# A change to a kernel

A Trainium2 kernel in raw Bass. Each change is traced through the code before it is run; then its result is given, and at the end why.

## The inputs

From the reference program:

~~~python
D_MODEL = 1024
BATCH = 1
SEQ = 1024
DEPTH = 1
DEC_BATCH = 1
DEC_SEQ = 512
PAST_LEN = 128
D_S5 = D_MODEL // 2
S5_GROUP = 16
S5_GROUPS = D_S5 // S5_GROUP
S5_STATE = 64
N_DIR = 2
D_CONV = D_MODEL // 2
CONV_WIDTH = 3
N_MEM = 256
XATTN_HEADS = 4
XATTN_HEAD_DIM = D_MODEL // XATTN_HEADS
D_FF = -(-8 * D_MODEL // (3 * 256)) * 256
N_GATES = 2
D_IN = D_S5 + 3 * D_CONV + N_GATES * D_MODEL
EPS = 1e-6
DT_MIN = 1e-3
DT_MAX = 1e-1
kernel_name = "hybrid_s5_shortconv_memxattn_encoder"
~~~

The reference program's inputs, by name, type and shape:

~~~text
x_prompt: float32 [1, 1024, 1024]
x_sample: float32 [1, 512, 1024]
mem_prompt: float32 [1, 256, 1024]
mem_sample: float32 [1, 256, 1024]
norm_mix_g: float32 [1, 1024]
w_in: float32 [1, 1024, 4096]
b_gate: float32 [1, 2048]
s5_a_re: float32 [1, 2, 32, 64]
s5_a_im: float32 [1, 2, 32, 64]
s5_log_dt: float32 [1, 2, 32]
s5_b_re: float32 [1, 2, 32, 64, 16]
s5_b_im: float32 [1, 2, 32, 64, 16]
s5_c_re: float32 [1, 2, 32, 16, 64]
s5_c_im: float32 [1, 2, 32, 16, 64]
s5_d: float32 [1, 512]
w_glu_a: float32 [1, 512, 1024]
w_glu_b: float32 [1, 512, 1024]
conv_w: float32 [1, 3, 512]
w_conv_out: float32 [1, 512, 1024]
w_o: float32 [1, 1024, 1024]
norm_xattn_g: float32 [1, 1024]
norm_mem_g: float32 [1, 1024]
w_q: float32 [1, 1024, 1024]
w_kv: float32 [1, 1024, 2048]
w_xo: float32 [1, 1024, 1024]
norm_ffn_g: float32 [1, 1024]
w_gate_up: float32 [1, 1024, 5632]
w_down: float32 [1, 2816, 1024]
norm_final_g: float32 [1024]
~~~

## The kernel

This version passes the check below. Parts that the changes do not touch are left out, as marked.

~~~python
import math
import concourse.bass as bass
from concourse import mybir
F32 = mybir.dt.float32
F32R = mybir.dt.float32r
I32 = mybir.dt.int32
ALU = mybir.AluOpType
ACT = mybir.ActivationFunctionType
AX = mybir.AxisListType
P = 128
D = 1024
KT = D // P
T_PROMPT, T_SAMPLE = 1024, 512
T = T_PROMPT + T_SAMPLE
BLK = 512
NB = T // BLK
# ... lines 17 to 19 left out
DH = 512
HT = DH // P
# ... lines 22 to 25 left out
GROUPS, GP, NS = 32, 16, 64
GD = 2 * GROUPS
C = 8
NC = T // C
NCP, NCS = T_PROMPT // C, T_SAMPLE // C
PAIRS = (NC + 4) // 2
SLOT_S = NCP + 2
LAGS = 2 * C - 1
NPOW = C + 1
SLOTW = 1024
RING = 6
STAGES = [("kv", 16, 1), ("u", 4, 3), ("conv", 12, 3), ("co", 4, 6), ("gate", 16, 3), ("glu", 8, 6),
          ("wo", 8, 3), ("q", 8, 3), ("xo", 16, 2)]
SLOT0, RES0 = {}, {}
_n = _q = 0
for _name, _slots, _per in STAGES:
    SLOT0[_name], RES0[_name] = _n, _q
# ... lines 43 to 46 left out
GRP, HB = T // 2, T // 4
RINGF, RAWS = 6, 3
G_STEPS = FT
G_ENTRIES, G_RAWS = 7 * FT + 4 * CHUNKS, 6 * CHUNKS
PAIR0 = 14
SIDE = 2
# ... lines 53 to 58 stand in the diff
PRODUCTS = ((0, B11), (1, T2), (0, B21), (1, T3), (2, T1), (3, T4), (2, B22))
LOG2E = 1.4426950408889634
LN2_HI, LN2_LO = 0.693359375, -2.12194440e-4
QUAD = 4
WROW = 20 * GP
SCAN_STEPS = NCP
ROUND = 12582912.0
TWO_PI = (6.28125, 0.0019350051879882812, 3.0199159819185e-07)
class Count:
# ... lines 68 to 74 left out
    def enter(self, i, each):
        self.base, self.each, self.raised = self.n, each, 0
        self.n = self.base + i * each
# ... lines 78 to 80 left out
def build(nc, io, scratch):
# ... lines 82 to 94 left out
    ident = keep("ident", [P])
# ... lines 96 to 104 left out
    s5d = keep("s5d", [GROUPS])
# ... lines 106 to 111 left out
    def at(name, kb, shape, dt=F32):
        assert w0 + kb * K + 4 * math.prod(shape) <= nc.sbuf_usable_end, name
        return nc.alloc_sbuf_tensor_at(name, [P] + shape, dt, offset=w0 + int(kb * K))
# ... lines 115 to 124 left out
    NT0 = at("NT0", 86, [BLK])
    PA = at("PA", 88, [16, GD])
    BX, BY, CX, CY, BBX, BBY = (at(n, 36 + 2 * i, [GROUPS, GP]) for i, n in
# ... lines 128 to 131 left out
    TB = at("TB", 76, [2, 4 * NPOW * GP])
    TC = at("TC", 80.5, [2, 4 * NPOW * GP])
    TX = at("TX", 85, [4 * NPOW * GP])
    UB = at("UB", 48, [2, C, NC])
    CIN = at("CIN", 0, [HT, 2, T], F32R)
    XC = at("XC", 48, [T + 1])
    Z = at("Z", 54.25, [T + 3])
    TT = at("TT", 60.5, [2, BLK])
    COS = at("COS", 73, [2, T])
    H = at("H", 0, [PAIRS, GD, 2])
# ... lines 142 to 155 stand in the diff
    COL = [at(f"COL{n}", kb, [T]) for n, kb in enumerate((0, 24))]
    SB = at("SB", 85, [T])
    HR = at("HR", 0, [KT, T])
    SQ2 = at("SQ2", 48, [2, T])
    ACC2 = at("ACC2", 82, [T])
    NT = at("NT", 88, [BLK])
# ... lines 162 to 164 left out
    VL = at("VL", 56, [2, 2, 4, P])
    PB = at("PB", 64, [2, 4, NMEM])
    PT = at("PT", 72, [2, 2, BLK])
    QL = at("QL", 80, [2, 2, BLK])
    def low(name, kb, shape, dt=F32):
# ... lines 170 to 176 stand in the diff
    AF = low("AF", 84, [2, 2, GRP], F32R)
    RINGS = (96, 104, 112, 100, 108, 116)
    EH = [low(f"EH{n}", kb, [BLK], F32R) for n, kb in enumerate(RINGS)]
    EL = [low(f"EL{n}", kb + 2, [BLK], F32R) for n, kb in enumerate(RINGS)]
    SW = [at(f"SW{n}", 48 + 2 * n, [BLK]) for n in range(4)]
# ... lines 182 to 187 left out
    FSQ = low("FSQ", 0, [2, KT, HB])
    FACC = low("FACC", 24, [2, HB])
    ON = [low(f"ON{g}", 48 * g, [2, KT, GRP], F32R) for g in range(2)]
    SQX = at("SQX", 72, [2, GRP])
    XT1, XT4, XB22 = (at(n, 75 + 6 * i, [HT, HB]) for i, n in enumerate(("XT1", "XT4", "XB22")))
# ... lines 193 to 195 left out
    XD = nc.dram_tensor("scratch_XD", (7, 2, P, HT, HB), F32).ap()
    U_d, CO_d, G_d, V_d, W_d, BB_d, L_d, M_d, Y_d, KV_d, Q_d = (
# ... lines 198 to 201 left out
    PS = [nc.alloc_psum_tensor(f"bank{i}", [P, BLK], F32) for i in range(8)]
    sem = {}
    def S(name):
        if name not in sem:
            sem[name] = nc.alloc_semaphore(name)
        return sem[name]
# ... lines 208 to 210 left out
    whi, wlo = S("weights_hi"), S("weights_lo")
    res, evac = S("results"), S("evacuated")
    def loop(eng, times):
        return eng.Fori(0, times)
    block = nc.Block()
    block.__enter__()
    def zcols(b):
        return slice(b * BLK + (b == 2), (b + 1) * BLK + (b == 2))
    def blk(b):
        return slice(b * BLK, (b + 1) * BLK)
    def bank(q):
        return PS[(q - RES0["u"]) % RING]
    def key_bank(n):
        return PS[n % 4]
    def states_of(g, slot, n, odd):
        pairs = slice((slot + 1 + odd) // 2, (slot + 1 + odd) // 2 + n // 2)
# ... lines 227 to 232 stand in the diff
        return PS[6 + b if j == XO_SLOTS - 1 else 2 * (j % 3) + b][:, 0:HB]
    def sums_bank(b):
        return PS[6 + b % 2]
    def gcol(g, b):
        return slice(g * GRP + b * HB, g * GRP + (b + 1) * HB)
    def acol(b):
        return slice(b * HB, (b + 1) * HB)
# ... lines 240 to 243 left out
    def operand(kind, rg, ru):
        gate, up = raw_tile(rg), raw_tile(ru)
        return (gate[:, 0:BLK], SW[1][:], gate[:, BLK:], SW[2][:], SW[0][:], up[:, BLK:], SW[3][:])[kind]
    def down_operand(m, rd):
        return RAW[(rd + m // 2) % RAWS][:, m % 2 * BLK:(m % 2 + 1) * BLK]
    def one(a, i):
        return a[:, i] if isinstance(i, int) else a[:, bass.ds(i, 1)].rearrange(
            {3: "p o a -> p (o a)", 4: "p o a b -> p (o a) b"}[len(a.shape)])
    def tile_of(a, i):
        return a[i] if isinstance(i, int) else a[bass.ds(i, 1)].rearrange("o p t -> p (o t)")
    @block.sync
    def _(sp):
        def weights(n, parity, i=0):
            if not (isinstance(i, int) and n + 2 * i < 2):
                sp.wait_ge(wlo, n - 1 + 2 * i)
# ... lines 259 to 270 left out
        sp.dma_start(s5d[0:GP, :], io["s5_d"]).then_inc(S("consts_in"), 16)
# ... lines 272 to 298 left out
        for j in range(4):
            weights(SLOT0["u"] + j + 2, j % 2)
            sp.wait_ge(evac, RES0["u"] + NB * (j + 1))
            sp.dma_start(U_d[j * P:(j + 1) * P], UB[:, j % 2]).then_inc(S(f"u_stored{j % 2}"), 16)
        with loop(nc.sync, 6) as i:
            for par in range(2):
                weights(SLOT0["conv"] + par + 2, par, i)
        u_rows = U_d.rearrange("(g p) s c -> p s g c", p=GP)
        def load_v(it, par):
            g = bass.ds(2 * it, 2)
            sp.dma_start(VN[:, par], V_d[:, g, :, :].rearrange("p g d c -> p (g d) c")).then_inc(S(f"s5a_in{par}"), 16)
        def load_w(it, par):
            g = bass.ds(2 * it, 2)
            sp.dma_start(WK[:, par].rearrange("p (g d) c -> p g d c", d=2),
                         W_d[:, g, :].rearrange("p g (d c) -> p g d c", d=2)[:, :, :, 0:P]
                         ).then_inc(S(f"s5a_in{par}"), 16)
            sp.dma_start(BBL[:, par].rearrange("p (d g) c -> p d g c", d=2),
# ... lines 316 to 328 stand in the diff
                sp.wait_ge(S("bb_stored"), 32)
                for par in range(2):
                    load_v(par, par)
                    load_w(par, par)
# ... lines 333 to 365 stand in the diff
                sp.wait_ge(S("gate_made"), 2 * NB * i + NB * (par + 1))
# ... lines 367 to 373 stand in the diff
            k, half = q // 2, q % 2
# ... lines 375 to 388 stand in the diff
                sp.wait_ge(S("merged_lo"), NB * (j - 1))
            for dst, src in ((COL[b][:], CO_d[j]), (G2L[:, b], G_d[KT + j]), (G1L[:, b], G_d[j])):
                sp.dma_start(dst, src).then_inc(S(f"glu_in{b}"), 16)
        glu_loads(0)
        for j in range(KT):
            weights(SLOT0["glu"] + j + 2, j % 2)
# ... lines 395 to 405 left out
        with loop(nc.sync, 3) as i:
# ... lines 407 to 423 left out
        for par in range(2):
# ... lines 425 to 433 left out
        for par in range(2):
# ... lines 435 to 442 left out
        def xo_weights(j):
            sp.wait_ge(wlo, SLOT0["xo"] + j - 1)
            sp.dma_start(WR[:, j % 2, :], io["W_all"][SLOT0["xo"] + j % KT]).then_inc(raw[j % 2], 16)
        def raw_load(r, slot, used):
            if used is not None:
                sp.wait_ge(S("entry_lo"), used)
            sp.dma_start(raw_tile(r)[:], io["W_all"][slot]).then_inc(S(f"raw{r % RAWS}"), 16)
# ... lines 450 to 461 left out
        for g in range(2):
# ... lines 463 to 477 left out
            if g == 0:
                raw_load(r + G_RAWS, FFN_W, n + G_ENTRIES - 5)
                raw_load(r + G_RAWS + 1, FFN_W + 1, n + G_ENTRIES - 2)
                for m in range(4, 7):
                    sp.wait_ge(S(f"staged_out{m % 3}"), staged_count(HT - 1, m))
# ... lines 483 to 497 left out
    def _(pool):
        step = Count(S("pool_step"))
        def then(ins):
            step.up(ins)
            pool.wait_ge(step.sem, step.n)
        def tt(out, a, b, op):
            then(nc.gpsimd.tensor_tensor(out, a, b, op))
# ... lines 505 to 507 left out
        for par in range(2):
# ... lines 509 to 532 left out
        for d in range(2):
# ... lines 534 to 553 left out
            with loop(nc.gpsimd, 4) as i:
                step.enter(i, 8)
                for par in range(2):
# ... lines 557 to 569 left out
                    nc.gpsimd.tensor_tensor(v, v, cut(TX, C), ALU.add).then_inc(S("tables_made"), 1)
                    pool.wait_ge(S("tables_made"), made + 1)
# ... lines 572 to 578 left out
                    nc.gpsimd.tensor_tensor(w, w, cut(TX, NPOW), ALU.add).then_inc(S("tables_made"), 1)
                    pool.wait_ge(S("tables_made"), made + 2)
# ... lines 581 to 596 left out
    def _(pe):
        def product(out, w, x, first, last, onto=False):
# ... lines 599 to 604 left out
        def xin(k, b):
            return XN[:, 0, k, blk(b)], XN[:, 1, k, blk(b)]
        def dense(q, i, each, par, tiles, ins):
            for r, (cols, b) in enumerate((t, b) for t in tiles for b in range(NB)):
                pe.wait_ge(evac, q + r - RING + 1 + each * i)
                for k, c in enumerate(cols):
                    last = product(bank(q + r)[:], wts(par, c), ins(k, b), k == 0, k == len(cols) - 1)
                last.then_inc(res, 1)
        def last_pair(name, norm):
            q = RES0[name] + NB * (KT - 2)
            pe.wait_ge(wlo, SLOT0[name] + KT - 1)
            dense(q, 0, 0, 0, K8, xin)
            q += NB
            pe.wait_ge(wlo, SLOT0[name] + KT)
# ... lines 619 to 627 left out
        def slots(name, times, tiles, ins, first=0):
            per = NB * len(tiles)
            with nc.tensor.Fori(first, times) as i:
                for par in range(2):
                    pe.wait_ge(wlo, SLOT0[name] + par + 1 + 2 * i)
                    dense(RES0[name] + per * par, i, 2 * per, par, tiles, ins)
        K8 = [list(range(KT))]
        K4 = [list(range(HT)), list(range(HT, 2 * HT))]
        def first_pair(name, ready, norm=None):
            q = RES0[name]
            pe.wait_ge(wlo, SLOT0[name] + 1)
            pe.wait_ge(evac, q - 4 if name == "u" else q + NB - RING)
            for k in range(KT):
                pe.wait_ge(*ready(k))
                for b in range(NB):
                    last = product(bank(q + b)[:], wts(0, k), xin(k, b), k == 0, k == KT - 1)
# ... lines 644 to 647 left out
            pe.wait_ge(wlo, SLOT0[name] + 2)
            q += NB
            for b in range(NB):
                pe.wait_ge(evac, q + b - RING + 1)
                for k in range(KT):
                    last = product(bank(q + b)[:], wts(1, k), xin(k, b), k == 0, k == KT - 1)
                last.then_inc(res, 1)
                if norm is not None and b == 0:
                    sums(norm, ACC2, range(2, NB))
        def first_half_pair(name, ready, ins):
            q = RES0[name]
# ... lines 659 to 666 stand in the diff
            pe.wait_ge(wlo, SLOT0[name] + 2)
            dense(q + 2 * NB, 0, 0, 1, K4, ins)
        def sums(norm, acc, blocks=range(NB)):
            if norm:
                pe.wait_ge(S("squares_added"), KT * norm)
            else:
                pe.wait_ge(S("x_acc"), KT)
            for b in blocks:
                if b == 2 and norm < 3:
                    pe.wait_ge(S("rms"), NB * norm + 1)
                nc.tensor.matmul(sums_bank(b)[:], ones[:], acc[:, blk(b)], start=True, stop=True
                                 ).then_inc(S("sums"), 1)
        def key(n):
            pe.wait_ge(wlo, n + 1)
# ... lines 681 to 687 left out
        def value(half, j):
            par = j % 2
            pe.wait_ge(wlo, KT + 4 * half + j + 1)
# ... lines 691 to 716 left out
        for b in range(NB):
            nc.tensor.matmul(PS[b][:], ones[:], ACC[:, blk(b)], start=True, stop=True).then_inc(S("sums"), 1)
        for j in range(1, 4):
            value(1, j)
        pe.wait_ge(S("rms"), NB)
        first_pair("u", lambda k: (S("x_lo"), k + 1))
# ... lines 723 to 732 stand in the diff
                pe.wait_ge(S(f"s5a_in{par}"), 48 * (i + 1))
                for j in range(4):
                    last = nc.tensor.transpose(PS[par][:, j * P:(j + 1) * P], VN[:, par, j, :], ident[:])
                last.then_inc(S("v_turned"), 1)
                if not isinstance(i, int):
                    pe.wait_ge(S("lags_staged"), it - 1)
                for g in range(2):
                    out = PS[6 + par][0:GP, g * LAGS * GP:(g + 1) * LAGS * GP]
                    bf, bb = BBL[:, par, g], BBL[:, par, 2 + g]
                    kf, kb = WK[:, par, 2 * g], WK[:, par, 2 * g + 1]
                    z = (C - 1) * GP
                    nc.tensor.matmul(out[:, z:z + GP], bb, kb[:, z:], start=True, stop=False)
                    nc.tensor.matmul(out[:, z:z + GP], bf, kf[:, 0:GP], start=False, stop=True)
                    nc.tensor.matmul(out[:, 0:z], bb, kb[:, 0:z], start=True, stop=True)
                    last = nc.tensor.matmul(out[:, z + GP:], bf, kf[:, GP:], start=True, stop=True)
                last.then_inc(S("lags"), 1)
                pe.wait_ge(S("v_staged"), it + 1)
# ... lines 750 to 755 stand in the diff
                                            u, start=True, stop=True)
                last.then_inc(S("states_fwd"), 1)
                for g in range(2):
                    u = one(U, 2 * it + g)
                    out = PS[4 + par][:, g * NC:(g + 1) * NC]
                    w = VT[:, par, (2 * g + 1) * P:(2 * g + 2) * P]
                    last = nc.tensor.matmul(out, w, u, start=True, stop=True)
                last.then_inc(S("states_bwd"), 1)
        s5a(0)
# ... lines 765 to 782 stand in the diff
                        o = out[:, c0:c0 + n]
                        h = H[:, slot // 2:(slot + n) // 2, d * GROUPS + QUAD * q + g, :]
                        last = nc.tensor.matmul((o[:, ::-1] if d else o).rearrange("p (s t) -> p s t", t=2),
                                                WO[q][:, g, d, :], h, start=False, stop=d == 0 and c0 > 0)
                if g % 2:
# ... lines 788 to 794 stand in the diff
        last_pair("wo", 1)
        first_pair("q", lambda k: (S("hn_lo"), k + 1), 1)
        slots("q", 4, K8, xin, first=1)
        pe.wait_ge(evac, RES0["xo"] - NB)
        def scores(n):
# ... lines 800 to 802 left out
            par, mem = n % 2, slice(b * BLK // T_PROMPT * NMEM, (b * BLK // T_PROMPT + 1) * NMEM)
# ... lines 804 to 847 left out
        for n in range(HEADS * NB):
# ... lines 849 to 851 left out
            else:
                if n == HEADS * NB - 2:
                    pe.wait_ge(wlo, SLOT0["xo"] + 1)
# ... lines 855 to 862 left out
        for j in range(1, XO_SLOTS):
# ... lines 864 to 869 left out
            pe.wait_ge(wlo, SLOT0["xo"] + j + 1)
# ... lines 871 to 879 left out
        def ffn_step(n, p, s, g, first=False, side=False):
# ... lines 881 to 968 left out
    def _(act):
        def copy(out, in_, scale=1.0):
            return nc.scalar.activation(out, in_, ACT.Copy, scale=scale)
        def hi(m, q, i=0, each=0, di=1):
# ... lines 973 to 975 left out
            copy(WHI[:, par, :], WR[:, par, :]).then_inc(whi, 1)
# ... lines 977 to 980 left out
        def roots(norm):
            for b in range(NB):
                act.wait_ge(S("sums"), NB * norm + b + 1)
                root(RB[:, blk(b)], sums_bank(b)[:]).then_inc(S("root"), 1)
# ... lines 985 to 988 left out
        def x_tile(k):
            act.wait_ge(S(f"x_in{k % 4}"), 16 * (k // 4 + 1))
            copy(XN[:, 0, k, :], XS[k % 4][:], gains[:, 0, k:k + 1]).then_inc(S("x_hi"), 1)
# ... lines 992 to 996 left out
        copy(WHI[:, 0, :], WR[:, 0, :]).then_inc(whi, 1)
        act.wait_ge(S("gains_in"), 16)
        for k in range(KT):
            if k % 2 == 0:
                act.wait_ge(S(f"mem_in{k // 2}"), 16)
            copy(MN[:, 0, k, :], MEM[:, k, :], gains[:, 1, k:k + 1]).then_inc(S("mem_hi"), 1)
        act.wait_ge(raw[1], 16)
        copy(WHI[:, 1, :], WR[:, 1, :]).then_inc(whi, 1)
# ... lines 1005 to 1015 left out
        for n in range(3, 2 * KT):
# ... lines 1017 to 1023 left out
            if n == KT + 5:
                for b in range(NB):
                    act.wait_ge(S("sums"), b + 1)
                    root(RB[:, blk(b)], PS[b][:]).then_inc(S("root"), 1)
# ... lines 1028 to 1031 left out
        with loop(nc.scalar, 2) as i:
            for par in range(2):
                act.wait_ge(S(f"kv_stored{par}"), 128 * i)
            for jj in range(2):
                j = 2 * i + jj
                for part in range(3):
# ... lines 1038 to 1044 left out
                    if part == 2:
                        if jj == 1:
                            act.wait_ge(S("tables_made"), 32 * i)
                        for b in range(NB):
                            n = NB * jj + b
                            act.wait_ge(S("cin"), n + 1 + 2 * NB * i)
                            apart()
                            copy(one(CIN, j)[:, 0, blk(b)], TT[:, n % 2, :]).then_inc(S("cin_hi"), 1)
# ... lines 1053 to 1055 left out
        def states_away(it, src, d, signal):
            src = src[:, 0:2 * NC].rearrange("p (g c) -> p g c", g=2)
            for slot, n, c in ((0, NCP, 0), (SLOT_S, NCS, NCP)):
                for odd in range(2):
                    dst = states_of(d * GROUPS + 2 * it, slot, n, odd)
                    copy(dst, src[:, :, c + odd:c + n:2]).then_inc(signal, 1)
        def s5a(i):
            for par in range(2):
                it = 2 * i + par
                act.wait_ge(S("v_turned"), it + 1)
                if not isinstance(i, int):
                    act.wait_ge(S("states_bwd"), it - 1)
                copy(VT[:, par, :], PS[par][:]).then_inc(S("v_staged"), 1)
                act.wait_ge(S("states_fwd"), it + 1)
                apart()
                states_away(it, PS[2 + par], 0, S("h_fwd"))
# ... lines 1072 to 1075 left out
        def gate(i):
            for par in range(2):
                hi_pair("gate", i, NB, par)
                act.wait_ge(S("gate_stored"), 32 * i + 16 * par)
                copy(bcol[:, par:par + 1], bgate[:, bass.ds(2 * i + par, 1)]).then_inc(S("bias"), 1)
                act.wait_ge(S("bias"), 2 * i + par + 1)
                for b in range(NB):
                    n = NB * par + b
                    act.wait_ge(evac, RES0["gate"] + n + 1 + 2 * NB * i)
                    nc.scalar.activation(GS[:, blk(b)], TG[:, n % 2, :], ACT.Sigmoid, bias=bcol[:, par:par + 1]
                                         ).then_inc(S("gate_made"), 1)
        for par in range(2):
            act.wait_ge(S(f"lags_stored{par}"), 128)
        with loop(nc.scalar, 8) as i:
            gate(i)
        def y_split(k):
            act.wait_ge(S(f"y_in{k}"), 128)
            if k == 1:
                act.wait_ge(S("gate_stored"), 16 * 2 * KT)
            copy(y_part(0, k).rearrange("p (c t) -> p c t", t=C), YL[:, k].rearrange("p t c -> p c t")
# ... lines 1096 to 1109 stand in the diff
                hi_pair("glu", i, 6, par)
                for b in range(NB):
                    act.wait_ge(evac, RES0["glu"] + 6 * par + b + 1 + 12 * i)
                    nc.scalar.activation(SB[:, blk(b)], SB[:, blk(b)], ACT.Sigmoid).then_inc(S("glu_gate"), 1)
                if isinstance(i, int) and par:
                    act.wait_ge(res, RES0["glu"] + 6 * KT)
                for b in range(NB):
                    act.wait_ge(S("merged"), NB * par + b + 1 + 2 * NB * i)
                    apart()
                    copy(one(XN[:, 0], j)[:, blk(b)], SB[:, blk(b)]).then_inc(S("merged_hi"), 1)
        with loop(nc.scalar, 3) as i:
            glu(i)
        glu(3)
# ... lines 1123 to 1144 left out
        def split_residual(name, norm):
            gain = gains[:, norm + 1, :]
            for k in range(KT):
# ... lines 1148 to 1152 left out
                copy(XN[:, 0, k, :], HR[:, k, :], gain[:, k:k + 1]).then_inc(S("hn_hi"), 1)
# ... lines 1154 to 1175 left out
        for n in range(HEADS * NB):
# ... lines 1177 to 1184 left out
            copy(PT[:, n % 2, 1, :], PS[5][:]).then_inc(S("pt_staged"), 1)
# ... lines 1186 to 1192 left out
        def entry_hi(n, p, src):
            copy(EH[p][:], src).then_inc(S("entry_hi"), 1)
# ... lines 1195 to 1205 left out
        def act_hi(s, kk, b):
            act.wait_ge(S("acts"), 2 * s + b + 1)
            copy(AF[:, 0, kk, acol(b)], (UP1, UP2)[b][:]).then_inc(S("act_hi"), 1)
        def ffn_step(n, p, s, odd, rg, ru, follow, rd, ng, nu, i, fresh=False, side=None, roots=None, close=False):
            for j in range(7):
# ... lines 1211 to 1215 left out
                if j == 0:
                    if not (isinstance(s, int) and s == 0):
                        act.wait_ge(S("summed"), 5 * s - 3)
                    copy(S1T[:], PS[0][:, 0:HB]).then_inc(S("first_kept"), 1)
# ... lines 1220 to 1253 left out
        def staged_hi(a, m, f, made):
# ... lines 1255 to 1259 left out
            copy(SH[m % 3][:], SF[f][:]).then_inc(S("staged_hi"), 1)
# ... lines 1261 to 1273 left out
        def x_hi(j):
            act.wait_ge(S("x_made"), (1, 6, 7, 5, 3, 8, 4)[j])
            copy(XH[j][:], (XF[0], XF[1], XF[2], XF[3], XT1, XT4, XB22)[j][:]).then_inc(S("x_high"), 1)
        def side_square(g, k):
            if g and k == 0:
                for m in range(4, 7):
                    act.wait_ge(S(f"staged_out{m % 3}"), staged_count(HT - 1, m))
# ... lines 1281 to 1291 left out
        for j in range(XO_SLOTS):
# ... lines 1293 to 1305 left out
            if j == 14:
                x_hi(2)
                x_hi(3)
                act.wait_ge(wlo, SLOT0["xo"] + XO_SLOTS - 1)
                next_hi(0, 0, 0, 0, 0, 1, 0)
            if j == 15:
# ... lines 1312 to 1314 left out
                act.wait_ge(wlo, SLOT0["xo"] + XO_SLOTS)
# ... lines 1316 to 1355 left out
    def _(dve):
        step = Count(S("vector_step"))
        def then(ins):
            step.up(ins)
            dve.wait_ge(step.sem, step.n)
        V = nc.vector
        def tt(out, a, b, op):
            then(V.tensor_tensor(out, a, b, op))
# ... lines 1364 to 1366 left out
        def lo(m, di_i=0):
            par = m % 2
            dve.wait_ge(whi, m + 1 + di_i)
            V.tensor_tensor(WLO[:, par, :], WR[:, par, :], WHI[:, par, :].bitcast(F32), ALU.subtract
                            ).then_inc(wlo, 1)
# ... lines 1372 to 1379 left out
        def reciprocals(norm):
            for b in range(NB):
                dve.wait_ge(S("root"), NB * norm + b + 1)
                newton(RB[:, blk(b)], sums_bank(b)[:], NT if norm else NT0).then_inc(S("rms"), 1)
# ... lines 1384 to 1441 left out
        def mem_sum(k):
            dve.wait_ge(S("mem_sq"), k + 1)
            if k:
                dve.wait_ge(S("mem_acc"), k)
                V.tensor_tensor(MACC[:], MACC[:], MSQ[:, k % 2, :], ALU.add).then_inc(S("mem_acc"), 1)
# ... lines 1447 to 1453 left out
        def values_out(half):
            for m in range(M2 // P):
                n = KT + 4 * half + m
                dve.wait_ge(res, KT + 4 * (half + 1))
                if half:
                    dve.wait_ge(S(f"kv_stored{n % 2}"), 16 * (KT // 2 + 2))
                V.tensor_scalar(VVS[:, m, :], PS[4 * half + m][:], rcol[:, m:m + 1], None, ALU.mult).then_inc(evac, 1)
        def x_tile(k):
# ... lines 1462 to 1466 left out
            if k:
                dve.wait_ge(S("x_acc"), k)
                V.tensor_tensor(ACC[:], ACC[:], SQ[:, k % 2, :], ALU.add).then_inc(S("x_acc"), 1)
# ... lines 1470 to 1493 left out
        for n in range(3, 2 * KT):
# ... lines 1495 to 1512 left out
            if n == KT + 6:
                for b in range(NB):
                    dve.wait_ge(S("root"), b + 1)
                    newton(RB[:, blk(b)], PS[b][:], NT0).then_inc(S("rms"), 1)
# ... lines 1517 to 1521 left out
        for par in range(2):
            dve.wait_ge(S(f"kv_stored{par}"), 128)
        for j in range(4):
            lo(SLOT0["u"] + j + 1)
            if j >= 2:
                dve.wait_ge(S(f"u_stored{j % 2}"), 16)
            for b in range(NB):
                src = take(RES0["u"] + NB * j + b)
                V.tensor_tensor(UB[:, j % 2, :, b * 64:(b + 1) * 64].rearrange("p s c -> p c s"),
                                src.rearrange("p (c s) -> p c s", s=C),
                                RB[:, blk(b)].rearrange("p (c s) -> p c s", s=C), ALU.mult).then_inc(evac, 1)
        for par in range(2):
            dve.wait_ge(S(f"u_stored{par}"), 32)
        for col in (0, T_PROMPT + 1, T + 2):
            step.up(V.memset(Z[:, col:col + 1], 0.0))
        dve.wait_ge(step.sem, step.n)
        with loop(V, 2) as i:
            step.enter(i, 2)
            for jj in range(2):
# ... lines 1541 to 1558 left out
                for w, z in ((0, 0), (2, 2)):
                    then(V.scalar_tensor_tensor(out=XC[:], in0=Z[:, z:z + T + 1], scalar=tap[:, w:w + 1],
                                                in1=XC[:], op0=ALU.mult, op1=ALU.add)) if w == 0 else \
                        V.scalar_tensor_tensor(out=XC[:], in0=Z[:, z:z + T + 1], scalar=tap[:, w:w + 1],
                                               in1=XC[:], op0=ALU.mult, op1=ALU.add).then_inc(S("conv"), 1)
                dve.wait_ge(S("conv"), jj + 1 + 2 * i)
                def cin_lo(b):
                    n = NB * jj + b
                    dve.wait_ge(S("cin_hi"), n + 1 + 2 * NB * i)
                    rest(one(CIN, j)[:, 1, blk(b)], TT[:, n % 2, :], one(CIN, j)[:, 0, blk(b)]
                         ).then_inc(S("cin_lo"), 1)
                for b in range(NB):
                    n = NB * jj + b
                    src = take(q + 6 + b, i, each)
                    if b == 2:
                        dve.wait_ge(S("cin_lo"), n - 1 + 2 * NB * i)
                    V.tensor_tensor(TT[:, n % 2, :], src, RB[:, blk(b)], ALU.mult
                                    ).then_inc(evac, 1)
                    dve.wait_ge(evac, q + 7 + b + each * i)
                    V.tensor_tensor(TT[:, n % 2, :], TT[:, n % 2, :], XC[:, zcols(b)], ALU.mult
                                    ).then_inc(S("cin"), 1)
                    if b:
                        cin_lo(b - 1)
                cin_lo(NB - 1)
            step.leave(2)
        def conv_out(i):
            for par in range(2):
                lo(SLOT0["co"] + par + 1, 2 * i)
                for e in range(2):
                    dve.wait_ge(S(f"co_stored{e}"), 32 * i + 16 * par)
                    for b in range(NB):
                        V.tensor_copy(COS[:, e, blk(b)], take(RES0["co"] + 6 * par + 3 * e + b, i, 12)
                                      ).then_inc(evac, 1)
        dve.wait_ge(S("tables_made"), 32)
        for par in range(2):
# ... lines 1594 to 1605 stand in the diff
                dve.wait_ge(S("lags"), it + 1)
# ... lines 1607 to 1614 stand in the diff
                    for odd in range(2):
# ... lines 1616 to 1622 stand in the diff
        dve.wait_ge(S("h_bwd"), 64)
        scan = Count(S("scan"))
        def advance(pair, step, both):
            def seqs(s, p0=0, p1=P):
                a = H[p0:p1, bass.ds(pair + s // 2, SLOT_S // 2 + 1 if both else 1), :, s % 2]
                return a[:, ::SLOT_S // 2, :] if both else a
            n = 2 if both else 1
            def wide(a, p0=0, p1=P):
                return a[p0:p1].unsqueeze(1).to_broadcast([p1 - p0, n, GD])
            half = P // 2
            nxt = seqs(step + 1)
            scan.up(V.tensor_tensor(S1[:, 0:n, :], seqs(step), wide(LR), ALU.mult))
            real = scan.n
            scan.up(V.tensor_tensor(S2[0:half, 0:n, :], seqs(step, half, P), wide(LI, half, P), ALU.mult))
            scan.up(V.tensor_tensor(S2[half:P, 0:n, :], seqs(step, 0, half), wide(LI, 0, half), ALU.mult))
            dve.wait_ge(scan.sem, real)
            scan.up(V.tensor_tensor(nxt, nxt, S1[:, 0:n, :], ALU.add))
            dve.wait_ge(scan.sem, scan.n)
            scan.up(V.tensor_tensor(nxt, nxt, S2[:, 0:n, :], ALU.add))
            dve.wait_ge(scan.sem, scan.n)
        def gates(i, both, pair, steps):
            for par in range(2):
                lo(SLOT0["gate"] + par + 1, 2 * i)
                for b in range(NB):
                    n = NB * par + b
                    src = take(RES0["gate"] + n, i, 2 * NB)
                    if both != "first" or n >= 2:
                        dve.wait_ge(S("gate_made"), n - 1 + 2 * NB * i)
                    V.tensor_tensor(TG[:, n % 2, :], src, RB[:, blk(b)], ALU.mult).then_inc(evac, 1)
                for s in range(steps[par]):
                    advance(pair, steps[0] * par + s, both is not False)
        gates(0, "first", 0, (8, 8))
        with V.Fori(1, 4) as i:
            scan.enter(i - 1, 80)
            gates(i, True, 8 * i, (8, 8))
            scan.leave(3)
        with V.Fori(4, 7) as i:
            scan.enter(i - 4, 90)
            gates(i, False, 9 * i - 4, (9, 9))
# ... lines 1662 to 1673 stand in the diff
                q = RES0["glu"] + 6 * par
                lo(SLOT0["glu"] + par + 1, 2 * i)
                dve.wait_ge(S("merged_lo"), NB * par + 2 * NB * i)
                for b in range(NB):
                    V.tensor_copy(SB[:, blk(b)], take(q + b, i, 12)).then_inc(evac, 1)
                def merged_lo(b):
                    n = NB * par + b
                    dve.wait_ge(S("merged_hi"), n + 1 + 2 * NB * i)
                    rest(one(XN[:, 1], j)[:, blk(b)], SB[:, blk(b)], one(XN[:, 0], j)[:, blk(b)]
                         ).then_inc(S("merged_lo"), 1)
                for b in range(NB):
# ... lines 1685 to 1687 left out
                    V.tensor_tensor(SB[:, blk(b)], src, SB[:, blk(b)], ALU.mult).then_inc(evac, 1)
                    dve.wait_ge(evac, q + NB + b + 1 + 12 * i)
                    dve.wait_ge(S(f"glu_in{par}"), 48 * (i + 1))
                    tt(SB[:, blk(b)], SB[:, blk(b)], G1L[:, par, blk(b)], ALU.mult)
                    dve.wait_ge(S("gated_conv"), j + 1)
                    V.tensor_tensor(SB[:, blk(b)], SB[:, blk(b)], G2L[:, par, blk(b)], ALU.add
# ... lines 1694 to 1702 left out
        def add_squares(norm, k, sq):
            dve.wait_ge(S("squares"), KT * (norm - 1) + k + 1)
            dve.wait_ge(S("squares_added"), KT * (norm - 1) + k)
            V.tensor_tensor(ACC2[:], ACC2[:], sq, ALU.add).then_inc(S("squares_added"), 1)
        def residual(name, norm, first):
            def pair(i):
                for par in range(2):
# ... lines 1710 to 1713 left out
                    for b in range(NB):
                        src = take(RES0[name] + NB * par + b, i, 2 * NB)
                        h = one(HR, j)[:, blk(b)]
                        V.tensor_tensor(h, src, XR[:, par, blk(b)] if first else h, ALU.add).then_inc(evac, 1)
# ... lines 1718 to 1723 left out
            def last(j):
                for b in range(NB):
# ... lines 1726 to 1729 left out
                    V.tensor_tensor(h, src, XR[:, j % 2, blk(b)] if first else h, ALU.add).then_inc(evac, 1)
# ... lines 1731 to 1762 left out
        def maxima(n):
            par = n % 2
            for half in range(2):
                dve.wait_ge(S("scores"), 2 * n + half + 1)
# ... lines 1767 to 1799 left out
        def entry_lo(n, p, src):
            dve.wait_ge(S("entry_hi"), n + 1)
            V.tensor_tensor(EL[p][:], src, EH[p][:].bitcast(F32), ALU.subtract).then_inc(S("entry_lo"), 1)
        def combine_two(s, rg, ru, i):
            gate, up = raw_tile(rg), raw_tile(ru)
            dve.wait_ge(S(f"raw{ru % RAWS}"), raw_count(ru, i))
            V.tensor_tensor(SW[0][:], up[:, 0:BLK], up[:, BLK:], ALU.add).then_inc(S("combined"), 1)
            dve.wait_ge(S(f"raw{rg % RAWS}"), raw_count(rg, i))
            dve.wait_ge(S("combined"), 4 * s + 1)
            V.tensor_tensor(SW[1][:], SW[0][:], gate[:, 0:BLK], ALU.subtract).then_inc(S("combined"), 1)
        def combine_rest(s, rg, ru):
            gate, up = raw_tile(rg), raw_tile(ru)
            V.tensor_tensor(SW[2][:], gate[:, 0:BLK], up[:, 0:BLK], ALU.subtract).then_inc(S("combined"), 1)
            dve.wait_ge(S("combined"), 4 * s + 2)
            V.tensor_tensor(SW[3][:], gate[:, BLK:], SW[1][:], ALU.subtract).then_inc(S("combined"), 1)
        def next_lo(kind, n, p, s, rg, ru, i):
            entry_lo(n, p, operand(kind, rg, ru))
        def with_first(out, bk, kept, made, j, s):
            dve.wait_ge(S("products"), 7 * s + j + 1)
            dve.wait_ge(*made)
            V.tensor_tensor(out[:], PS[bk][:, 0:HB], kept[:], ALU.add).then_inc(S("summed"), 1)
        def gated(s, b):
            dve.wait_ge(S("silu"), 2 * s + b + 1)
            dve.wait_ge(S("summed"), 5 * s + (4, 3)[b])
            up, gate = (UP1, UP2)[b], (SG1, SG2)[b]
            V.tensor_tensor(up[:], up[:], gate[:], ALU.mult).then_inc(S("acts"), 1)
# ... lines 1826 to 1885 left out
        def down_add(d, g, m):
            for r in range(4):
                dve.wait_ge(S("down_made"), 16 * d + 4 * m + r + 1)
                h = HR[:, 2 * m + r // 2, gcol(g, r % 2)]
                V.tensor_tensor(h, PS[4 + r][:, 0:HB], h, ALU.add).then_inc(S("down_added"), 1)
        def last_add(d, b, k):
            dve.wait_ge(S("down_made"), 16 * d + 8 * b + k + 1)
            h = HR[:, k, gcol(d // CHUNKS, b)]
            V.tensor_tensor(h, PS[2 + (8 * b + k + 2) % RING][:, 0:HB], h, ALU.add).then_inc(S("down_added"), 1)
# ... lines 1895 to 1918 left out
        def side_add(g, k):
            dve.wait_ge(S("side_squares"), KT * g + k + 1)
            if k:
                dve.wait_ge(S("side_added"), KT * g + k)
                V.tensor_tensor(FA[:], FA[:], FS[:], ALU.add).then_inc(S("side_added"), 1)
# ... lines 1924 to 1980 left out
        for j in range(XO_SLOTS):
            if 0 < j < XO_SLOTS - 1:
                lo(SLOT0["xo"] + j + 1)
            if 1 <= j <= KT:
                dve.wait_ge(S("squares"), KT + j)
                dve.wait_ge(S("squares_added"), KT + j - 1)
                V.tensor_tensor(FA[:], FA[:], SQX[:, (j - 1) % 2, :], ALU.add).then_inc(S("squares_added"), 1)
# ... lines 1988 to 2020 left out
            for b in range(2):
                dve.wait_ge(res, RES0["xo"] + 2 * j + b + 1)
                h = HR[:, j % KT, gcol(j // KT, b)]
                V.tensor_tensor(h, xo_bank(j, b), h, ALU.add).then_inc(evac, 1)
# ... lines 2025 to 2056 left out
        def final_add(b, k):
            dve.wait_ge(S("final_squares"), KT * b + k + 1)
            if k:
                dve.wait_ge(S("final_added"), 7 * b + k)
                V.tensor_tensor(FACC[:, b, :], FACC[:, b, :], FSQ[:, b, k, :], ALU.add).then_inc(S("final_added"), 1)
# ... lines 2062 to 2081 left out
def kernel(**inputs):
# ... lines 2083 to 2094 left out
    co = tiles(a["w_conv_out"][0]).reshape(4, 2, P, 512).transpose(0, 2, 1, 3).reshape(4, P, SLOTW)
    glu = np.concatenate([tiles(a["w_glu_b"][0]), tiles(a["w_glu_a"][0])], 2)
# ... lines 2097 to 2113 left out
    half = np.where(np.arange(P) < P // 2, -1.0, 1.0)
# ... lines 2115 to 2144 left out
~~~

## The check

Each version is built for the chip and then run in the instruction-level simulator with its race detector on. The run must end, and the outputs must be finite and agree with the reference within bounds. A version can fail by a data race, a semaphore race, a deadlock, NaN or inf, wrong values, a read of memory that it has not written, or a refusal by the build. The simulator fills memory that was never written with NaN and refuses most reads of bytes that still belong to an earlier tile.

## Change 1, to the kernel above

~~~diff
--- before.py
+++ after.py
@@ -53,6 +53,7 @@
 STAGE0 = SIDE
 FFN_W = SLOT0["xo"] + KT
 XO_SLOTS = 2 * KT
+Y_SPLITS = (GROUPS // 4, 3 * GROUPS // 8, GROUPS // 2 - 1)
 B11, T2, B21, T3, T1, T4, B22 = range(7)
 STAGED = (T1, B11, T3, B22, T2, B21, T4)
 OPIECES = (((0, 0, BLK, 0),), ((0, BLK, GRP, 0), (1, 0, 2 * BLK - GRP, GRP - BLK)), ((1, 2 * BLK - GRP, GRP, 0),))
@@ -142,14 +143,13 @@
     U = at("U", 49, [GROUPS, NC])
     VT = at("VT", 73, [2, 4 * P])
     LL = at("LL", 79, [2, 2, LAGS * GP])
-    DM = at("DM", 83, [GROUPS, GP])
     VN = at("VN", 85, [2, 4, P])
     WK = at("WK", 89, [2, 4, P])
     BBL = at("BBL", 93, [2, 4, GP])
     S1, S2 = at("S1", 91, [2, GD]), at("S2", 92, [2, GD])
     TG = at("TG", 73, [2, BLK])
     GS = at("GS", 77, [T])
-    WO, ML = [at("WO0", 83, [QUAD, 2, P])], [at("ML0", 87, [QUAD, P])]
+    WO, ML = [at("WO0", 83, [QUAD, 2, P])], [at(f"ML{q}", 87 + 2 * q, [QUAD, P]) for q in range(2)]
     YHL = at("YHL", 0, [2, HT, T], F32R)
     YH1 = at("YH1", 73, [2, T], F32R)
     G1L, G2L = at("G1L", 48, [2, T]), at("G2L", 60, [2, T])
@@ -170,7 +170,7 @@
         return nc.alloc_sbuf_tensor_at(name, [P] + shape, dt, offset=base + int(kb * K))
     YL = low("YL", 0, [HT, C, NC])
     WO += [low(f"WO{q}", 42 + 6 * q, [QUAD, 2, P]) for q in range(1, GROUPS // QUAD)]
-    ML += [low(f"ML{q}", 46 + 6 * q, [QUAD, P]) for q in range(1, GROUPS // QUAD)]
+    ML += [low(f"ML{q}", 46 + 6 * q, [QUAD, P]) for q in range(2, GROUPS // QUAD)]
     XH = [low(f"XH{n}", 12 * n, [HT, HB], F32R) for n in range(7)]
     XL = [low(f"XL{n}", 12 * n + 6, [HT, HB], F32R) for n in range(7)]
     XF = [low(f"XF{n}", 12 * n + 6, [HT, HB]) for n in range(7)]
@@ -227,6 +227,10 @@
         return H[:, pairs, bass.ds(g, 2), 1 - odd].rearrange("p s g -> p g s")
     def y_part(low, k):
         return YHL[:, low, k] if k > 1 else YH1[:, low] if k else XN[:, low, KT - 1]
+    def y_block(a, b):
+        return a[:, blk(b)].rearrange("p (c t) -> p c t", t=C)
+    def yl_block(b):
+        return YL[:, HT - 1, :, b * BLK // C:(b + 1) * BLK // C].rearrange("p t c -> p c t")
     def s5b_in(q):
         return S(f"s5b_in{q // 2 + 1 if q > 1 else q}")
     def xo_bank(j, b):
@@ -316,13 +320,6 @@
                          BB_d[:, :, g, :].rearrange("d p g c -> p d g c")).then_inc(S(f"s5a_in{par}"), 16)
         for j in range(4):
             weights(SLOT0["co"] + j + 2, j % 2)
-            if j == 0:
-                sp.wait_ge(S("cin_lo"), NB * HT)
-                sp.wait_ge(S("tables_made"), 32)
-                for par in range(2):
-                    sp.wait_ge(S(f"u_stored{par}"), 32)
-                for s in range(C):
-                    sp.dma_start(U[GP * s:GP * (s + 1)], u_rows[:, s]).then_inc(S("u_in"), 16)
             if j == 2:
                 for par in range(2):
                     sp.wait_ge(S(f"tables_stored{par}"), 2 * 4 * 32)
@@ -333,33 +330,48 @@
             for e in range(2):
                 sp.wait_ge(evac, RES0["co"] + 6 * j + 3 * (e + 1))
                 sp.dma_start(CO_d[2 * j + e], COS[:, e, :]).then_inc(S(f"co_stored{e}"), 16)
-        def s5a(i, last=False):
+            if j == 0:
+                sp.wait_ge(S("cin_lo"), NB * HT)
+                sp.wait_ge(S("tables_made"), 32)
+                for par in range(2):
+                    sp.wait_ge(S(f"u_stored{par}"), 32)
+            if j < 2:
+                for s in range(4 * j, 4 * j + 4):
+                    sp.dma_start(U[GP * s:GP * (s + 1)], u_rows[:, s]).then_inc(S("u_in"), 16)
+        def s5a_loads(it, par):
+            sp.wait_ge(S("v_turned"), it + 1)
+            load_v(it + 2, par)
+            sp.wait_ge(S("lags"), it + 1)
+            load_w(it + 2, par)
+        def store_lags(it, par):
+            sp.wait_ge(S("lags_staged"), it + 1)
+            sp.dma_start(L_d[:, bass.ds(2 * it, 2), :], LL[0:GP, par].rearrange("p a b -> p a b")
+                         ).then_inc(S(f"lags_stored{par}"), 16)
+        for par in range(2):
+            s5a_loads(par, par)
+        for par in range(2):
+            store_lags(par, par)
+        with nc.sync.Fori(1, 7) as i:
             for par in range(2):
-                it = 2 * i + par
-                if not last:
-                    sp.wait_ge(S("v_turned"), it + 1)
-                    load_v(it + 2, par)
-                    sp.wait_ge(S("lags"), it + 1)
-                    load_w(it + 2, par)
-                sp.wait_ge(S("lags_staged"), it + 1)
-                sp.dma_start(L_d[:, bass.ds(2 * it, 2), :], LL[0:GP, par].rearrange("p a b -> p a b")
-                             ).then_inc(S(f"lags_stored{par}"), 16)
-        with loop(nc.sync, 7) as i:
-            s5a(i)
-        s5a(7, last=True)
+                s5a_loads(2 * i + par, par)
+                store_lags(2 * i + par, par)
+        for par in range(2):
+            store_lags(14 + par, par)
         for par in range(2):
             sp.wait_ge(S(f"lags_stored{par}"), 8 * 16)
         for s in range(C):
             sp.dma_start(M_d[GP * s:GP * (s + 1)],
                          L_d[:, :, (C - 1 - s) * GP:(C - 1 - s) * GP + P]).then_inc(S("m_stored"), 16)
-        def s5b_loads(q):
-            g = slice(QUAD * q, QUAD * (q + 1))
-            sp.dma_start(WO[q][:].rearrange("p g d c -> p g (d c)"), W_d[:, g, GP:GP + 2 * P]
-                         ).then_inc(s5b_in(q), 16)
-            sp.dma_start(ML[q][:], M_d[:, g, :]).then_inc(s5b_in(q), 16)
+        def load_wo(q):
+            sp.dma_start(WO[q][:].rearrange("p g d c -> p g (d c)"),
+                         W_d[:, QUAD * q:QUAD * (q + 1), GP:GP + 2 * P]).then_inc(s5b_in(q), 16)
+        def load_ml(q):
+            sp.dma_start(ML[q][:], M_d[:, QUAD * q:QUAD * (q + 1), :]).then_inc(s5b_in(q), 16)
         sp.wait_ge(S("m_stored"), 128)
         sp.wait_ge(S("states_bwd"), 16)
-        s5b_loads(0)
+        load_wo(0)
+        for q in range(2):
+            load_ml(q)
         with loop(nc.sync, 8) as i:
             for par in range(2):
                 weights(SLOT0["gate"] + par + 2, par, i)
@@ -367,7 +379,9 @@
                 sp.dma_start(tile_of(G_d, 2 * i + par), GS[:]).then_inc(S("gate_stored"), 16)
         sp.wait_ge(res, RES0["glu"])
         for q in range(1, GROUPS // QUAD):
-            s5b_loads(q)
+            load_wo(q)
+            if q > 1:
+                load_ml(q)
         sp.wait_ge(S("gate_stored"), 16 * 2 * KT)
         y_rows = Y_d.rearrange("(t p) g c -> g p t c", p=GP)
         def load_y(q):
@@ -375,14 +389,8 @@
             sp.wait_ge(S(f"y_stored{k}"), 16 * (half + 1))
             for g in range(4 * half, 4 * half + 4):
                 sp.dma_start(YL[GP * g:GP * (g + 1), k], y_rows[8 * k + g]).then_inc(S(f"y_in{k}"), 16)
-        quads = GROUPS // QUAD
-        for q in range(quads):
-            if q:
-                load_y(q - 1)
-            sp.wait_ge(S("y_made"), 2 * (q + 1))
-            g = slice(QUAD * q, QUAD * (q + 1))
-            sp.dma_start(Y_d[:, g, :], U[:, g, :]).then_inc(S(f"y_stored{q // 2}"), 16)
-        load_y(quads - 1)
+        for q in range(GROUPS // QUAD):
+            load_y(q)
         def glu_loads(j):
             b = j % 2
             if j >= 2:
@@ -659,8 +667,13 @@
             pe.wait_ge(wlo, SLOT0[name] + 1)
             pe.wait_ge(evac, q)
             for k in range(HT):
-                pe.wait_ge(*ready(k))
+                if k < HT - 1:
+                    pe.wait_ge(*ready(k, NB - 1 if name == "co" else 0))
                 for n in range(2 * NB):
+                    if k == HT - 1 and n < NB:
+                        pe.wait_ge(*ready(k, n))
+                    if k == 0 and name == "glu" and n == 4:
+                        pe.wait_ge(S("y_made"), GROUPS // 2)
                     last = product(bank(q + n)[:], wts(0, n // NB * HT + k), ins(k, n % NB), k == 0, k == HT - 1)
                     if k == HT - 1:
                         last.then_inc(res, 1)
@@ -723,10 +736,9 @@
         slots("u", 2, K8, xin, first=1)
         slots("conv", 6, K8, xin)
         cin = lambda k, b: (CIN[:, k, 0, blk(b)], CIN[:, k, 1, blk(b)])
-        first_half_pair("co", lambda k: (S("cin_lo"), NB * (k + 1)), cin)
+        first_half_pair("co", lambda k, b: (S("cin_lo"), NB * k + 1 + b), cin)
         slots("co", 2, K4, cin, first=1)
-        pe.wait_ge(evac, RES0["gate"])
-        pe.wait_ge(S("u_in"), 128)
+        pe.wait_ge(evac, RES0["gate"] - 5)
         def s5a(i):
             for par in range(2):
                 it = 2 * i + par
@@ -750,6 +762,9 @@
                 if not isinstance(i, int):
                     pe.wait_ge(S("h_fwd"), 4 * (it - 1))
                     pe.wait_ge(S("h_bwd"), 4 * (it - 1))
+                elif par == 0:
+                    pe.wait_ge(S("u_in"), 128)
+                    pe.wait_ge(evac, RES0["gate"])
                 for g in range(2):
                     u = one(U, 2 * it + g)
                     last = nc.tensor.matmul(PS[2 + par][:, g * NC:(g + 1) * NC], VT[:, par, 2 * g * P:(2 * g + 1) * P],
@@ -765,18 +780,24 @@
         with nc.tensor.Fori(1, 8) as i:
             s5a(i)
         pe.wait_ge(S("v_staged"), 16)
+        pe.wait_ge(S("h_fwd"), 60)
+        pe.wait_ge(wlo, SLOT0["gate"] + 1)
+        dense(RES0["gate"], 0, 0, 0, K8, xin)
         pe.wait_ge(S("h_fwd"), 64)
         pe.wait_ge(S("h_bwd"), 64)
-        slots("gate", 8, K8, xin)
-        pe.wait_ge(evac, RES0["glu"])
+        pe.wait_ge(wlo, SLOT0["gate"] + 2)
+        dense(RES0["gate"] + NB, 0, 0, 1, K8, xin)
+        slots("gate", 8, K8, xin, first=1)
         pe.wait_ge(S("scan"), SCAN_STEPS * 5)
         for q in range(GROUPS // QUAD):
             pe.wait_ge(s5b_in(q), 64 if q > 1 else 32)
             for g in range(QUAD):
                 it = 2 * q + g // 2
+                if g % 2 == 0 and it == 2:
+                    pe.wait_ge(evac, RES0["glu"])
                 if g % 2 == 0 and it >= 4:
                     pe.wait_ge(S("y_made"), it - 3)
-                out = PS[4 + it % 4][:, g % 2 * NC:(g % 2 + 1) * NC]
+                out = PS[4 + (it + 2) % 4][:, g % 2 * NC:(g % 2 + 1) * NC]
                 nc.tensor.matmul(out, ML[q][:, g, :], U[:, QUAD * q + g, :], start=True, stop=False)
                 for d in (1, 0):
                     for c0, n, slot in ((0, NCP, 0), (NCP, NCS, SLOT_S)):
@@ -788,7 +809,7 @@
                     last.then_inc(S("s5_out"), 1)
         yin = lambda k, b: (y_part(0, k)[:, blk(b)], y_part(1, k)[:, blk(b)])
         pe.wait_ge(S("y_made"), GROUPS // 2 - 2)
-        first_half_pair("glu", lambda k: (S("y_lo"), k + 1), yin)
+        first_half_pair("glu", lambda k, b: (S("y_lo"), k + 1 + b), yin)
         slots("glu", 4, K4, yin, first=1)
         first_pair("wo", lambda k: (S("merged_lo"), NB * (k + 1)))
         slots("wo", 3, K8, xin, first=1)
@@ -1096,14 +1117,17 @@
                  ).then_inc(S("y_hi"), 1)
         for it in range(GROUPS // 2):
             act.wait_ge(S("s5_out"), it + 1)
-            nc.scalar.activation(U[:, 2 * it:2 * it + 2, :], PS[4 + it % 4][:, 0:2 * NC].rearrange(
+            nc.scalar.activation(U[:, 2 * it:2 * it + 2, :], PS[4 + (it + 2) % 4][:, 0:2 * NC].rearrange(
                 "p (g c) -> p g c", g=2), ACT.Gelu_apprx_tanh).then_inc(S("y_made"), 1)
-            if it == GROUPS // 4:
-                y_split(0)
-            if it == 3 * GROUPS // 8:
-                y_split(1)
-        for k in range(2, HT):
-            y_split(k)
+            if it % 2:
+                act.wait_ge(S("y_made"), it + 1)
+                g = slice(QUAD * (it // 2), QUAD * (it // 2 + 1))
+                act.dma_start(Y_d[:, g, :], U[:, g, :]).then_inc(S(f"y_stored{it // 4}"), 16)
+            if it in Y_SPLITS:
+                y_split(Y_SPLITS.index(it))
+        act.wait_ge(S(f"y_in{HT - 1}"), 128)
+        for b in range(NB):
+            copy(y_block(y_part(0, HT - 1), b), yl_block(b)).then_inc(S("y_hi"), 1)
         def glu(i):
             for par in range(2):
                 j = 2 * i + par
@@ -1594,12 +1618,10 @@
             dve.wait_ge(S(f"tables_stored{par}"), 2 * 4 * 32)
         with loop(V, 2) as i:
             conv_out(i)
+        for slot in (0, SLOT_S):
+            then(V.memset(H[:, slot // 2, :, 0], 0.0))
         for e in range(2):
             dve.wait_ge(S(f"co_stored{e}"), 64)
-        tt(DM[0:GP], ident[0:GP, 0:GP].unsqueeze(1).to_broadcast([GP, GROUPS, GP]),
-           s5d[0:GP, :].unsqueeze(2).to_broadcast([GP, GROUPS, GP]), ALU.mult)
-        for slot in (0, SLOT_S):
-            then(V.memset(H[:, slot // 2, :, 0], 0.0))
         def s5a(i):
             for par in range(2):
                 it = 2 * i + par
@@ -1607,8 +1629,13 @@
                 dve.wait_ge(S(f"lags_stored{par}"), 16 * i)
                 then(V.tensor_copy(LL[0:GP, par], PS[6 + par][0:GP, 0:2 * LAGS * GP].rearrange(
                     "p (g l) -> p g l", g=2)))
-                lag0 = LL[0:GP, par, :, (C - 1) * GP:C * GP]
-                V.tensor_tensor(lag0, lag0, DM[0:GP, bass.ds(2 * it, 2), :], ALU.add).then_inc(S("lags_staged"), 1)
+                def skip(g):
+                    lag0 = LL[0:GP, par, g, (C - 1) * GP:C * GP]
+                    return V.scalar_tensor_tensor(out=lag0, in0=ident[0:GP, 0:GP],
+                                                  scalar=s5d[0:GP, bass.ds(2 * it + g, 1)], in1=lag0,
+                                                  op0=ALU.mult, op1=ALU.add)
+                then(skip(0))
+                skip(1).then_inc(S("lags_staged"), 1)
                 dve.wait_ge(S("states_bwd"), it + 1)
                 src = PS[4 + par][:, 0:2 * NC].rearrange("p (g c) -> p g c", g=2)
                 for slot, n, c in ((0, NCP, 0), (SLOT_S, NCS, NCP)):
@@ -1616,7 +1643,7 @@
                         dst = states_of(GROUPS + 2 * it, slot, n, odd)
                         V.tensor_copy(dst, src[:, :, c:c + n][:, :, ::-1][:, :, odd::2]).then_inc(S("h_bwd"), 1)
         with loop(V, 8) as i:
-            step.enter(i, 2)
+            step.enter(i, 4)
             s5a(i)
             step.leave(8)
         dve.wait_ge(S("h_fwd"), 64)
@@ -1662,12 +1689,16 @@
             scan.leave(3)
         gates(7, False, (SCAN_STEPS - 10) // 2, (10, 0))
         assert scan.n == 5 * SCAN_STEPS
-        for k in range(HT):
+        for k in range(HT - 1):
             dve.wait_ge(S("y_hi"), k + 1)
             V.tensor_tensor(y_part(1, k).rearrange("p (c t) -> p c t", t=C),
                             YL[:, k].rearrange("p t c -> p c t"),
                             y_part(0, k).rearrange("p (c t) -> p c t", t=C).bitcast(F32), ALU.subtract
                             ).then_inc(S("y_lo"), 1)
+        for b in range(NB):
+            dve.wait_ge(S("y_hi"), HT + b)
+            V.tensor_tensor(y_block(y_part(1, HT - 1), b), yl_block(b),
+                            y_block(y_part(0, HT - 1), b).bitcast(F32), ALU.subtract).then_inc(S("y_lo"), 1)
         def glu(i):
             for par in range(2):
                 j = 2 * i + par
~~~

### Trace

1. Hunks in order.
- `Y_SPLITS` = (8, 12, 15).
- `DM` is dropped; `ML1` moves to kb 89.
- New `y_block`/`yl_block` helpers.
- Sync: the `U` loads are split over j = 0 and 1 and follow the CO stores; the s5a loads and stores are reordered; `load_wo`/`load_ml` are split; the Y stores leave sync.
- PE: block-wise `ready(k, n)`, an earlier start of s5a and of the first gate slots, and S5 banks `4 + (it + 2) % 4`.
- ACT: the Y stores are issued from ACT; the last split is done by block.
- DVE: H memsets move earlier; the skip term uses `scalar_tensor_tensor`; `step.enter(i, 4)`; the last `y_lo` is done by block.

2. Space. `ML` is 4·128·4 = 2048 bytes, so ML0 is 87–89 KiB and ML1 is 89–91, below S1 at 91. Does ML1 land on live WK (89–93)? It is loaded after `states_bwd` ≥ 16. The states_bwd matmuls follow every lags matmul on PE, and matmuls complete in program order, so WK is dead. SB (85–91) is written only in glu, after PE's q = 1. Clean.

3. U loads. U (49–73) overlaps UB, XC, Z and TT. The waits on `cin_lo` 12, `tables_made` 32 and both `u_stored` moved along, ahead of the first load. PE needs all 128 of `u_in` before its first read of U, under `elif par == 0`. Only the full sum of the eight DMAs is awaited. Fine.

4. Early s5a on PE. `evac` ≥ RES0["gate"] − 5 means bank 0 of the last six co results has been read. The first transpose writes PS[0], and the lags write PS[6]. PS[2] and, later, PS[1] come after `evac` ≥ RES0["gate"]. VT (73–77) lies on COS, so does ACT's copy to VT overtake the COS store? The earlier `evac` wait did not cover that store either; the ACT lines just before its s5a(0) call are left out, so nothing is concluded from it.

5. Sync s5a. Trip 0: loads for it = 2 and 3 after `lags` 1 and 2, then stores 0 and 1. PE's it = 1 needs no `lags_staged`, and DVE needs `lags_stored` ≥ 0, so `lags` 2 arrives. i = 1: PE's it = 2 needs `lags_staged` 1; DVE then needs `lags_stored0` ≥ 16, which store 0 gives. i = 6 loads 14 and 15; the tail stores 14 and 15, making eight per parity. No cycle.

6. Skip term. Per parity there are two `then` calls, the copy and `skip(0)`, hence 4 per trip, matching `step.enter(i, 4)`. `skip(1)` raises `lags_staged` after `skip(0)` has been awaited. The scalar is [16, 1] of s5d; the operands all start at partition 0. The H memsets overlap CIN, but `conv_out` has taken every co result by then, so PE's CIN reads are complete.

7. Gate start. RES0["gate"] − RES0["u"] = 12 + 36 + 24 = 72, so the first slot uses banks 0, 1, 2. `v_staged` 16 frees PS[0] and PS[1]; `h_fwd` 60 = 4·15 covers it = 14, the last user of PS[2]. The second slot uses 3, 4, 5 after both 64 waits. Closed.

8. S5 banks. it = 0..3 use 6, 7, 4, 5. Banks 6 and 7 last held lags, long since copied; bank 4 waits for `evac` RES0["glu"]. From it = 4, `y_made` ≥ it − 3 frees the bank. it = 12..15 use 6, 7, 4, 5. Glu starts at offset 120, so n = 0..3 use banks 0..3, and n = 4 waits for `y_made` 16. Good.

9. Splits. `y_hi` counts k = 0, 1, 2 as 1..3 and blocks as 4..6; DVE waits `HT + b` = 4..6. `y_lo` is awaited as k + 1 + b, reaching 4, 5, 6 at k = 3. `y_split(2)` writes YHL over H only after `s5_out` 16, past PE's last H read. Its `y_in2` comes from stores at it = 9 and 11, already issued. No deadlock.

10. The Y stores. Old code: `if q: load_y(q - 1)` came before store q on sync, and `load_y` holds `sp.wait_ge(S(f"y_stored{k}"), 16 * (half + 1))`. So store 0 had landed before store 1 was issued. New code on ACT: `act.dma_start(Y_d[:, g, :], U[:, g, :]).then_inc(S(f"y_stored{it // 4}"), 16)` at odd it. At it = 1 and it = 3 both go to `y_stored0`; 5 and 7 to `y_stored1`; 9 and 11 to `y_stored2`; 13 and 15 to `y_stored3`.

11. Is there any wait between it = 1 and it = 3 that follows store 0's completion? ACT there does `s5_out` waits, gelu and `y_made` ≥ 4, its own counter. PE's it = 2, 3 wait on `evac` and `s5b_in`. None depends on `y_stored0` or `y_in0`. The first ACT wait on `y_in0` is `y_split(0)` at it = 8. So stores 0 and 1 can be in flight together, both raising `y_stored0`.

12. Sync's `load_y(0)` waits `y_stored0` ≥ 16. That 16 may come from store 0, store 1 or a mix. Does the common ACT queue order them? The Trainium skill's DMA page says completion is not FIFO per issuing engine, and warns that with two DMAs on one semaphore a wait for the first can pass early through the second's increments; it asks for one semaphore per in-flight slot. Nothing closes this. `load_y(0)` then reads Y_d groups 0–3 per `y_rows[0..3]`'s rows without proof that store 0 landed, a DRAM hazard that follows from the same wait. The second waits, at 32, are full sums and sound.

13. The same pattern recurs for k = 1 and 2 (5/7, 9/11). At k = 3, between it = 13 and 15 ACT has no `y_in3` wait either. Other shared counters are safe: `s5b_in` pairs are awaited at the full 64, or 32 for q = 0 and 1.

14. Weighing. The one fault found is the ambiguous ≥ 16 wait on `y_stored{k}`, present on every schedule as a missing order even when the timing is benign. The possible DRAM race behind it is a consequence and is met after the wait. Buffer moves, bank rotation and counters otherwise hold. The forecast is a semaphore race; the remaining doubt is whether same-queue DMA increments are treated as ordered.

Verdict before the run: it fails with a semaphore race (chance of passing: 13 in 100).

### Result

The version failed with a semaphore race.

~~~text
SemaphoreRace: SP (I-579) waits for semaphore $148 y_stored0 >= 16, which can be met by Activation (I-13412) (incremented it to 16) and also by Activation (I-13418) (incremented it to 32): on hardware the wait may pass after either.
~~~

## Trying a fix

Step 12 found this fault: I-574's kind of wait, here SP's I-579 for `y_stored0` >= 16 in `load_y(0)`, is satisfiable by either ACT store, I-13412 or I-13418. Only their full sum, 32, proves both landed; awaiting it needs no extra semaphore and leaves ACT unblocked.

~~~diff
--- before.py
+++ after.py
@@ -387,5 +387,5 @@
         def load_y(q):
             k, half = q // 2, q % 2
-            sp.wait_ge(S(f"y_stored{k}"), 16 * (half + 1))
+            sp.wait_ge(S(f"y_stored{k}"), 32)
             for g in range(4 * half, 4 * half + 4):
                 sp.dma_start(YL[GP * g:GP * (g + 1), k], y_rows[8 * k + g]).then_inc(S(f"y_in{k}"), 16)
~~~

Each `y_stored{k}` is raised by exactly two stores, so 32 counts both and nothing is left to race, for all four k. Even-half loads now wait for the odd store, but `y_split(0)`, `y_split(1)` and `y_split(2)` stand at it = 8, 12 and 15, after both their stores, and the last split follows it = 15: no deadlock. The main doubt is a second fault hidden so far, such as VT over the COS store. Chance of passing: 83 in 100.

The patched version passed the check.

The run confirms that waiting for 32 removes the race and that the moved buffers and counts hold in the simulator; it was not run on a chip. The patch cures the fault with more order than needed: each even-half `load_y` also waits for the odd store, giving up that overlap. In the try's cause, "I-574's kind of wait" has no support: the message names only I-579 as the waiter.

## Why change 1 failed

The Trainium skill's DMA page decides it: completion is not FIFO per issuing engine, and increments of two DMAs in flight on one semaphore can mix. Among such DMA increments, an uncounted one is safe only when ordered after the wait or after the counted ones. Before the change `load_y(0)`, with its wait, preceded store 1 on sync. A chip could be harmed: `load_y(0)` could read stale `Y_d` rows (not run).

The trace in hindsight. Steps 10 to 12 decided it and hold. The closing doubt, whether same-queue DMA increments count as ordered, is settled by the message: they do not. Step 4's question about `VT` over `COS` rested on left-out ACT lines; the patched version keeps those lines and passes. The DRAM hazard named in step 12 is a consequence of the same wait and goes with the repair.

To carry over. When DMAs move to another engine's queue, look for the wait that used to sit between two DMAs raising one semaphore: if a consumer waits for less than the full sum, each increment that the wait does not count must be ordered after that wait or after the increments it counts, or each in-flight DMA needs its own semaphore. Otherwise the consumer has to wait for the full sum.
